# A change to a kernel

A Trainium2 kernel in Tile for eight cores. Each change is traced through the code before it is run; then its result is given, and at the end why.

## The inputs

From the reference program:

~~~python
D_MODEL = 2048
BATCH = 1
SEQ = 256
DEPTH = 1
MEM_TOKENS = 256
HEAD_DIM = 64
N_Q_HEADS = 16
N_KV_HEADS = 4
Q_PER_KV = N_Q_HEADS // N_KV_HEADS
ATTN_WIDTH = N_Q_HEADS * HEAD_DIM
KV_WIDTH = N_KV_HEADS * HEAD_DIM
WINDOW = 128
BLOCK = 128
ROPE_THETA = 10000.0
CONV_WIDTH = 1024
CONV_K = 3
X_HEADS = 4
X_HEAD_DIM = 128
X_WIDTH = X_HEADS * X_HEAD_DIM
FFN_HIDDEN = -(-(8 * D_MODEL) // (3 * 256)) * 256
EPS = 1e-6
IN_SIZES = (ATTN_WIDTH, KV_WIDTH, KV_WIDTH, CONV_WIDTH, CONV_WIDTH, CONV_WIDTH, D_MODEL, D_MODEL)
IN_WIDTH = ATTN_WIDTH + 2 * KV_WIDTH + 3 * CONV_WIDTH + 2 * D_MODEL
kernel_name = "hybrid_gated_swa_shortconv_xattn_block"
_drawn_inputs = setup_float32
def setup_float32(seed: int = 0) -> dict:
    key = jax.random.key(0)
    ks = jax.random.split(key, 20)
    f32 = jnp.float32
    def w(k, shape, fan_in):
        return jax.random.normal(k, shape, f32) * (fan_in ** -0.5)
    def gain(k, shape):
        return 1.0 + 0.01 * jax.random.normal(k, shape, f32)
    return {
        "x": jax.random.normal(ks[0], (BATCH, SEQ, D_MODEL), f32),
        "mem": jax.random.normal(ks[1], (BATCH, MEM_TOKENS, D_MODEL), f32),
        "g_mix": gain(ks[2], (DEPTH, D_MODEL)),
        "w_in": w(ks[3], (DEPTH, D_MODEL, IN_WIDTH), D_MODEL),
        "conv_w": w(ks[4], (DEPTH, CONV_K, CONV_WIDTH), CONV_K),
        "attn_sinks": 0.5 * jax.random.normal(ks[5], (DEPTH, N_Q_HEADS), f32),
        "w_attn_proj": w(ks[6], (DEPTH, ATTN_WIDTH, D_MODEL), ATTN_WIDTH),
        "w_conv_proj": w(ks[7], (DEPTH, CONV_WIDTH, D_MODEL), CONV_WIDTH),
        "w_mix_out": w(ks[8], (DEPTH, D_MODEL, D_MODEL), D_MODEL),
        "g_xattn": gain(ks[9], (DEPTH, D_MODEL)),
        "g_mem": gain(ks[10], (DEPTH, D_MODEL)),
        "w_xq": w(ks[11], (DEPTH, D_MODEL, X_WIDTH), D_MODEL),
        "w_xkv": w(ks[12], (DEPTH, D_MODEL, 2 * X_WIDTH), D_MODEL),
        "w_xo": w(ks[13], (DEPTH, X_WIDTH, D_MODEL), X_WIDTH),
        "g_ffn": gain(ks[14], (DEPTH, D_MODEL)),
        "w_ffn_in": w(ks[15], (DEPTH, D_MODEL, 2 * FFN_HIDDEN), D_MODEL),
        "w_ffn_out": w(ks[16], (DEPTH, FFN_HIDDEN, D_MODEL), FFN_HIDDEN),
        "g_final": gain(ks[17], (D_MODEL,)),
    }
def setup_float32(seed=0):
    import zlib
    import numpy as np
    out = dict(_drawn_inputs(seed))
    spreads = {}
    factors = {'g_mix': 5.835,
     'attn_sinks': 200.0,
     'g_xattn': 64.0,
     'g_mem': 64.0,
     'g_ffn': 200.0,
     'g_final': 179.84}
    for name, (base, spread) in spreads.items():
        noise = np.random.default_rng([zlib.crc32(name.encode()), seed]).standard_normal(out[name].shape)
        drawn = base * np.exp(spread * noise) if base else spread * noise
        out[name] = __import__('jax').numpy.asarray(drawn.astype(out[name].dtype))
    for name, factor in factors.items():
        out[name] = (out[name] * factor).astype(out[name].dtype)
    return out
def setup_inputs():
    return {k: jnp.asarray(v).astype(jnp.bfloat16) for k, v in setup_float32(0).items()}
~~~

## The kernel

This version passes the check below.

~~~python
import numpy as np
from concourse import mybir
import concourse.bass as bass
BF = mybir.dt.bfloat16
F32 = mybir.dt.float32
FH = mybir.dt.float16
FR = mybir.dt.float32r
ACT = mybir.ActivationFunctionType
OP = mybir.AluOpType
AX = mybir.AxisListType
G8 = [list(range(8))]
ALL = ("core_a", "core_b", "hbm")
EPS = 1e-6
def input_shard_spec():
    return {
        "attn_sinks": (None, ALL),
        "conv_w": (None, None, ALL),
        "w_attn_proj": (None, None, ALL),
        "w_conv_proj": (None, None, ALL),
        "w_mix_out": (None, None, ALL),
        "w_xq": (None, ALL, None),
        "w_xkv": (None, None, ALL),
        "w_xo": (None, None, ALL),
        "w_ffn_out": (None, ALL, None),
    }
def _consts():
    inv = 10000.0 ** (-np.arange(32, dtype=np.float64) / 32)
    ang = np.arange(256, dtype=np.float64)[None, :] * inv[:, None]
    cos, sin = np.cos(ang), np.sin(ang)
    c = np.concatenate([cos, cos, cos, cos], 0)
    s = np.concatenate([-sin, sin, -sin, sin], 0)
    pq = np.zeros((128, 128))
    dk = np.zeros((128, 128))
    pk = np.zeros((128, 128))
    for d in range(128):
        pq[d + 32 if d % 64 < 32 else d - 32, d] = 1.0
        e = d % 64
        dk[e, d] = 1.0
        pk[e + 32 if e < 32 else e - 32, d] = 1.0
    k = np.arange(128)
    own = np.where(k[None, :] > k[:, None], 1.0, 0.0)
    prev = np.where(k[None, :] <= k[:, None], 1.0, 0.0)
    return np.eye(128).astype(np.float32), np.concatenate([c, s, pq, dk, pk, prev, own], 1).astype(np.float16)
def kernel(tc, ins, outs):
    nc = tc.nc
    out = outs[0]
    pe, dve, act, pool, sp = nc.tensor, nc.vector, nc.scalar, nc.gpsimd, nc.sync
    pid = sp.partition_id()
    eye_np, const_np = _consts()
    eye_d = nc.inline_tensor(eye_np, name="eye_c")
    const_d = nc.inline_tensor(const_np, name="const_c")
    def dep(after, before):
        tc.add_manual_dep(
            after.ins, before.ins.name,
            mybir.DependencyInfo(mybir.DependencyClass.Sync, mybir.DependencyReason.DATA), reason="")
    with tc.sbuf_pool(name="big", bufs=1) as big, tc.sbuf_pool(name="sm", bufs=1) as sm, \
            tc.psum_pool(name="ps", bufs=8) as pp, \
            tc.manual_schedule(engines={mybir.EngineType.SP, mybir.EngineType.PE,
                                        mybir.EngineType.Activation, mybir.EngineType.DVE}):
        KB = 1024
        def bt(shape, dt, name, off):
            return big.tile(shape, dt, name=name, offset=int(off * KB))
        def st(shape, dt, name, bufs=1, tag=None):
            return sm.tile(shape, dt, name=name, tag=tag or name, bufs=bufs)
        cur = {"ea": 120.0, "eb": 108.0, "ec": 164.0, "rx": 168.0, "ffn": 60.0, "wg": 104.0, "lt": 156.0}
        size = {F32: 4, FR: 4, BF: 2, FH: 2}
        def rt(region, shape, dt, name):
            n = size[dt]
            for d in shape[1:]:
                n *= d
            o = cur[region]
            cur[region] = o + -(-n // 32) * 32 / KB
            return bt(shape, dt, name, o)
        def bank(shape, dt, name):
            return pp.tile(shape, dt, name=name, tag="bank")
        def tmp(name):
            return st([128, 256], F32, name, bufs=6, tag="tmp")
        def tt(eng, o, a, b, op):
            return eng.tensor_tensor(o, a, b, op=op)
        act.preload_act_table_set("natural_log_exp_and_others")
        eye32 = st([128, 128], F32, "eye32")
        pm = st([16, 128], BF, "pm")
        prm = st([67, 128], BF, "prm")
        xn = bt([128, 2, 2048], BF, "xn", 0)
        x_v = ins["x"][0].rearrange("(h p) c -> p h c", p=128)
        def vec(n):
            return (ins[n] if n == "g_final" else ins[n][0]).rearrange("(k p) -> k p", p=128)
        sp.dma_start(out=eye32[:], in_=eye_d[:, :])
        act.dma_start(out=pm[:], in_=vec("g_mix"))
        for c in range(4):
            sp.dma_start(out=xn[:, :, 512 * c:512 * c + 512], in_=x_v[:, :, 512 * c:512 * c + 512])
        w_in = ins["w_in"][0].rearrange("(k p) c -> p k c", p=128)
        wcv = [bt([128, 16, 128], BF, f"wcv{i}", 40 + 4 * i) for i in range(3)]
        wq = bt([128, 16, 128], BF, "wq", 52)
        wkv = bt([128, 16, 128], BF, "wkv", 56)
        wg = bt([128, 2, 16, 256], BF, "wg", 60)
        cst = rt("ea", [128, 1152], FH, "cst")
        sinkb = st([128, 2], BF, "sinkb")
        def ld_conv(i):
            sp.dma_start(out=wcv[i][:], in_=w_in[:, :, bass.ds(pid * 128 + 1536 + 1024 * i, 128)])
        ld_conv(0)
        sp.dma_start(out=wkv[:, :, 0:64], in_=w_in[:, :, bass.ds((pid // 2) * 64 + 1024, 64)])
        sp.dma_start(out=wkv[:, :, 64:128], in_=w_in[:, :, bass.ds((pid // 2) * 64 + 1280, 64)])
        sp.dma_start(out=wq[:], in_=w_in[:, :, bass.ds(pid * 128, 128)])
        sp.dma_start(out=cst[:], in_=const_d[:, :])
        for i, n in enumerate(["g_mem", "g_xattn", "g_ffn", "g_final"]):
            sp.dma_start(out=prm[16 * i:16 * i + 16, :], in_=vec(n))
        sp.dma_start(out=prm[64:67, :], in_=ins["conv_w"][0])
        sp.dma_start(out=sinkb[:], in_=ins["attn_sinks"][0].partition_broadcast(128))
        ld_conv(1)
        ld_conv(2)
        def ld_gate(i):
            for k in range(2):
                sp.dma_start(out=wg[:, i, 8 * k:8 * k + 8, :], in_=w_in[:, 8 * k:8 * k + 8, bass.ds(pid * 256 + 4608 + 2048 * i, 256)])
        ld_gate(0)
        ld_gate(1)
        memn = bt([128, 2, 2048], BF, "memn", 0)
        m_v = ins["mem"][0].rearrange("(h p) c -> p h c", p=128)
        for c in range(2):
            sp.dma_start(out=memn[:, :, 1024 * c:1024 * c + 1024], in_=m_v[:, :, 1024 * c:1024 * c + 1024])
        xon = st([128, 2, 256], BF, "xon")
        sp.dma_start(out=xon[:], in_=x_v[:, :, bass.ds(pid * 256, 256)])
        wcp = bt([128, 8, 256], BF, "wcp", 112)
        wap = bt([128, 8, 256], BF, "wap", 116)
        wxkv = bt([128, 16, 128], BF, "wxkv", 108)
        wmix = bt([128, 16, 256], BF, "wmix", 120)
        mix_v = ins["w_mix_out"][0].rearrange("(k p) c -> p k c", p=128)
        wxq = bt([128, 2, 512], BF, "wxq", 164)
        wxo = bt([128, 4, 256], BF, "wxo", 166)
        w1t = [bt([128, 2, 1408], BF, f"w1t{i}", (40 + 5.5 * i) if i < 3 else (76 + 5.5 * (i - 3))) for i in range(8)]
        w2t = [bt([128, 2048], BF, f"w2t{i}", 4 * i) for i in range(6)]
        f_v = ins["w_ffn_in"][0].rearrange("(k p) (a c) -> p k a c", p=128, a=2)
        def ld(dst, srcv, gate=None):
            d = sp.dma_start(out=dst, in_=srcv)
            if gate is not None:
                dep(d, gate)
        def ld_ffn_in(i, gate=None):
            for a, dst, off, n in ((0, 0, 0, 704), (1, 768, 0, 640), (1, 704, 640, 64)):
                ld(w1t[i][:, :, dst:dst + n], f_v[:, 2 * i:2 * i + 2, a, bass.ds(pid * 704 + off, n)], gate if dst == 0 else None)
        cva = bt([128, 8, 2, 256], BF, "cva", 128)
        ata = bt([128, 8, 256], BF, "ata", 136)
        msa = bt([128, 2, 2, 8, 2, 128], BF, "msa", 140)
        eqr = [rt("rx", [128, 8, 80], F32, f"eqr{h}") for h in range(2)]
        oxa = [rt("rx", [128, 8, 64], BF, f"oxa{h}") for h in range(2)]
        kva = bt([128, 8, 2, 256], BF, "kva", 156)
        u3a = [rt("rx", [128, 8, 258], BF, f"u3a{h}") for h in range(2)]
        ccm = tc.collective(replica_groups=G8, shared_outs=[msa[:], kva[:], cva[:], ata[:]] + [t[:] for t in eqr + oxa + u3a], sems=13)
        cc = ccm.__enter__()
        AG = dict(repeat="R p f -> S p R f")
        A2A = dict(rearrange="R p (S f) -> S p R f", sizes={"S": 8})
        nsem = [0]
        def send(dst, srcv, acq, **kw):
            i = nsem[0]
            nsem[0] += 1
            inc = cc.remote_dma_broadcast_einops(dst, srcv, remote_sem=cc.sems[i], **kw)
            cc.wait_inc(cc.sems[i], inc, acquire=[acq])
        eyeb = st([128, 128], BF, "eyeb")
        eyeh = st([128, 128], FH, "eyeh")
        ones32 = st([128, 128], F32, "ones32")
        epst = st([128, 1], F32, "epst")
        dve.memset(ones32[:], 1.0)
        dve.memset(epst[:], EPS)
        dve.tensor_copy(eyeb[:], eye32[:])
        dve.tensor_copy(eyeh[:], eye32[:])
        pm_ps = bank([128, 16], BF, "pm_ps")
        pe.transpose(pm_ps[:], pm[:], eyeb[0:16, 0:16])
        g_mix = st([128, 16], F32, "g_mix")
        dve.tensor_copy(g_mix[:], pm_ps[:])
        def load_T8(nat, q, g, hi, lo, nm):
            tps = [bank([128, 4, 2, 128], BF, f"{nm}tp{q}{i}") for i in range(2)]
            for k in range(8):
                for h in range(2):
                    kk = 8 * q + k
                    pe.transpose(tps[k % 2][:, k // 2, h, :], nat[:, h, kk * 128:kk * 128 + 128], eyeb[:])
            for k in range(8):
                kk = 8 * q + k
                srcv = tps[k % 2][:, k // 2, :, :].rearrange("p h f -> p (h f)")
                act.activation(hi[:, kk, :], srcv, ACT.Copy, scale=g[:, kk:kk + 1])
                dve.scalar_tensor_tensor(lo[:, kk, :], srcv, g[:, kk:kk + 1], hi[:, kk, :], op0=OP.mult, op1=OP.subtract)
        def rsq(dst, srcv, nm):
            ln = st(list(dst.shape), F32, f"{nm}lnv")
            act.activation(ln[:], srcv, ACT.Ln, scale=1.0 / 2048, bias=epst[:])
            act.activation(dst, ln[:], ACT.Exp, scale=-0.5)
        def diag(r, n, nm):
            dg = tmp(f"{nm}dg")
            for h in range(n):
                dve.tensor_scalar(dg[:, 128 * h:128 * h + 128], eye32[:], r[:, h:h + 1], None, op0=OP.mult)
            return dg
        def row_bcast(dg, n, nm):
            rp = bank([128, 128 * n], F32, f"{nm}rp")
            pe.matmul(rp[:], ones32[:], dg[:, 0:128 * n], start=True, stop=True)
            R = st([128, 128 * n], F32, f"{nm}R")
            act.copy(R[:], rp[:])
            return R
        def sumsq(nat, nm):
            ss = st([128, 2], F32, f"{nm}ss")
            for h in range(2):
                act.activation(nat[:, h, :], nat[:, h, :], ACT.Square, accum_out=ss[:, h:h + 1])
            r = st([128, 2], F32, f"{nm}r")
            rsq(r[:], ss[:], nm)
            return r
        def acc(p, w, u, n0, n):
            for k in range(16):
                mm = pe.matmul(p, w(k), u[:, k, :], start=(n0 + k == 0), stop=(n0 + k == n - 1))
            return mm
        def sigmoid_(t, shape_sl):
            act.activation(t, t, ACT.Exp, scale=-1.0)
            act.activation(t, t, ACT.Ln, bias=1.0)
            act.activation(shape_sl, t, ACT.Exp, scale=-1.0)
        uh = bt([128, 16, 256], FH, "uh", 8)
        ul = bt([128, 16, 256], FH, "ul", 16)
        ur = bt([128, 16, 256], FR, "ur", 24)
        for q in range(2):
            load_T8(xn, q, g_mix, uh, ul, "x")
            for i in range(2):
                ks = slice(8 * q + 4 * i, 8 * q + 4 * i + 4)
                tt(pool, ur[:, ks, :], uh[:, ks, :], ul[:, ks, :], OP.add)
        r1 = sumsq(xn, "x")
        mask = st([128, 256], BF, "mask")
        dve.tensor_scalar(mask[:], cst[:, 896:1152], -1e30, None, op0=OP.mult)
        dg1 = diag(r1, 2, "x")
        z_ps = bank([128, 256], F32, "z_ps")
        acc(z_ps[:], lambda k: wcv[0][:, k, :], uh, 0, 32)
        acc(z_ps[:], lambda k: wcv[0][:, k, :], ul, 16, 32)
        kv_ps = bank([128, 256], F32, "kv_ps")
        acc(kv_ps[:], lambda k: wkv[:, k, :], uh, 0, 16)
        q_ps = bank([128, 256], F32, "q_ps")
        acc(q_ps[:], lambda k: wq[:, k, :], uh, 0, 16)
        R = row_bcast(dg1, 2, "x")
        qraw, kraw = rt("eb", [128, 256], FH, "qraw"), rt("eb", [64, 256], FH, "kraw")
        act.copy(kraw[:], kv_ps[0:64, :])
        act.activation(qraw[:], q_ps[:], ACT.Copy, scale=0.125)
        gb_ps = bank([128, 256], F32, "gb_ps")
        acc(gb_ps[:], lambda k: wcv[1][:, k, :], uh, 0, 32)
        prm_ps = bank([128, 67], BF, "prm_ps")
        pe.transpose(prm_ps[:], prm[:], eyeb[0:67, 0:67])
        kd = bank([128, 2, 256], F32, "kd")
        Pq, Dk, Pk = cst[:, 512:640], cst[:, 640:768], cst[:, 768:896]
        pe.matmul(kd[:, 0, :], Dk[0:64, :], kraw[:], start=True, stop=True)
        pe.matmul(kd[:, 1, :], Pk[0:64, :], kraw[:], start=True, stop=True)
        qrot = bank([128, 256], F32, "qrot")
        pe.matmul(qrot[:], Pq, qraw[:], start=True, stop=True)
        cosR, sinR = rt("ea", [128, 256], F32, "cosR"), rt("ea", [128, 256], F32, "sinR")
        tt(dve, cosR[:], cst[:, 0:256], R[:], OP.mult)
        tt(dve, sinR[:], cst[:, 256:512], R[:], OP.mult)
        vT = rt("eb", [128, 256], BF, "vT")
        tt(dve, vT[64:128, :], kv_ps[64:128, :], R[64:128, :], OP.mult)
        qT, kT = rt("eb", [128, 256], FH, "qT"), rt("eb", [128, 256], FH, "kT")
        t1, t2, t3, t4 = tmp("t1"), tmp("t2"), tmp("t3"), tmp("t4")
        tt(dve, t3[:], kd[:, 0, :], cosR[:], OP.mult)
        tt(dve, t4[:], kd[:, 1, :], sinR[:], OP.mult)
        tt(dve, kT[:], t3[:], t4[:], OP.add)
        tt(dve, t1[:], qraw[:], cosR[:], OP.mult)
        tt(dve, t2[:], qrot[:], sinR[:], OP.mult)
        tt(dve, qT[:], t1[:], t2[:], OP.add)
        zr = rt("ea", [128, 256], F32, "zr")
        tt(dve, zr[:], z_ps[:], R[:], OP.mult)
        prmT = st([128, 67], F32, "prmT")
        act.copy(prmT[:], prm_ps[:])
        g_mem, cw = prmT[:, 0:16], prmT[:, 64:67]
        sk4 = st([128, 2, 2], F32, "sk4")
        act.copy(sk4[:], sinkb[:].unsqueeze(2).broadcast_to([128, 2, 2]))
        sk = sk4[:].rearrange("p a b -> p (a b)")
        acc(gb_ps[:], lambda k: wcv[1][:, k, :], ul, 16, 32)
        vtp = bank([128, 2, 64], BF, "vtp")
        for b in range(2):
            pe.transpose(vtp[:, b, :], vT[64:128, 128 * b:128 * b + 128], eyeb[64:128, 64:128])
        v2 = rt("eb", [128, 2, 2, 64], BF, "v2")
        for b in range(2):
            act.copy(v2[:, :, b, :], vtp[:])
        gc_ps = bank([128, 256], F32, "gc_ps")
        acc(gc_ps[:], lambda k: wcv[2][:, k, :], uh, 0, 32)
        gbr = rt("ea", [128, 256], F32, "gbr")
        tt(dve, gbr[:], gb_ps[:], R[:], OP.mult)
        mx = st([128, 4], F32, "mx")
        S = []
        for h in range(2):
            s = bank([128, 384], F32, f"S{h}")
            S.append(s)
            hs = slice(64 * h, 64 * h + 64)
            pe.matmul(s[:, 0:128], qT[hs, 0:128], kT[hs, 0:128], start=True, stop=False)
            pe.matmul(s[:, 0:128], eyeb[:], mask[:, 128:256], start=False, stop=True)
            pe.matmul(s[:, 128:384], qT[hs, 128:256], kT[hs, :], start=True, stop=False)
            pe.matmul(s[:, 128:384], eyeb[:], mask[:], start=False, stop=True)
            dve.tensor_reduce(mx[:, 2 * h:2 * h + 1], s[:, 0:128], axis=AX.X, op=OP.max)
            dve.tensor_reduce(mx[:, 2 * h + 1:2 * h + 2], s[:, 128:384], axis=AX.X, op=OP.max)
        m4, nm4, dse, es4, sum4, rd4 = [st([128, 4], F32, f"sm{i}") for i in range(6)]
        tt(dve, m4[:], mx[:], sk, OP.max)
        dve.tensor_scalar(nm4[:], m4[:], -1.0, None, op0=OP.mult)
        tt(dve, dse[:], sk, m4[:], OP.subtract)
        acc(gc_ps[:], lambda k: wcv[2][:, k, :], ul, 16, 32)
        P = [rt("ec", [128, 384], FH, f"P{h}") for h in range(2)]
        act.activation(es4[:], dse[:], ACT.Exp)
        for h in range(2):
            for b in range(2):
                sl = slice(0, 128) if b == 0 else slice(128, 384)
                i = 2 * h + b
                act.activation(P[h][:, sl], S[h][:, sl], ACT.Exp, bias=nm4[:, i:i + 1], accum_out=sum4[:, i:i + 1])
        wgr = bt([128, 2, 16, 256], FR, "wgr", 76)
        for k in range(2):
            pool.tensor_copy(wgr[:, 0, 8 * k:8 * k + 8, :], wg[:, 0, 8 * k:8 * k + 8, :])
        for k in range(2):
            pool.tensor_copy(wgr[:, 1, 8 * k:8 * k + 8, :], wg[:, 1, 8 * k:8 * k + 8, :])
        tt(dve, rd4[:], sum4[:], es4[:], OP.add)
        dve.reciprocal(rd4[:], rd4[:])
        PN = [rt("ec", [128, 384], FH, f"PN{h}") for h in range(2)]
        for h in range(2):
            for b in range(2):
                sl = slice(0, 128) if b == 0 else slice(128, 384)
                dve.tensor_scalar(PN[h][:, sl], P[h][:, sl], rd4[:, 2 * h + b:2 * h + b + 1], None, op0=OP.mult)
        cz = rt("ea", [128, 258], F32, "cz")
        pool.memset(cz[:, 0:2], 0.0)
        gcr, y0, y1 = tmp("gcr"), tmp("y0"), tmp("y1")
        tt(dve, gcr[:], gc_ps[:], R[:], OP.mult)
        tt(dve, cz[:, 2:258], zr[:], gcr[:], OP.mult)
        dve.tensor_scalar(y0[:], cz[:, 0:256], cw[:, 0:1], None, op0=OP.mult)
        dve.scalar_tensor_tensor(y1[:], cz[:, 1:257], cw[:, 1:2], y0[:], op0=OP.mult, op1=OP.add)
        dve.scalar_tensor_tensor(y0[:], cz[:, 2:258], cw[:, 2:3], y1[:], op0=OP.mult, op1=OP.add)
        yf = tmp("yf")
        tt(dve, yf[:], y0[:], gbr[:], OP.mult)
        cvs = rt("ec", [128, 2, 256], BF, "cvs")
        dve.tensor_copy(cvs[:, 0, :], yf[:])
        tt(dve, cvs[:, 1, :], yf[:], cvs[:, 0, :], OP.subtract)
        sig = [st([128, 2, 256], F32, f"sig{i}") for i in range(2)]
        gate_mm = []
        g_pss = {}
        def gate(i, j):
            g_ps = g_pss[i, j] = bank([128, 256], F32, f"g_ps{i}{j}")
            gate_mm.append(acc(g_ps[:], lambda k: wgr[:, i, k, 128 * j:128 * j + 128], ur, 0, 16))
        def gate_evac(i, j):
            t = tmp(f"gt{i}{j}")
            tt(dve, t[:], g_pss[i, j][:], R[:], OP.mult)
            dve.tensor_scalar(t[:], t[:], -44.0, None, op0=OP.max)
            sigmoid_(t[:], sig[i][:, j, :])
        send(cva[:].rearrange("p r a f -> p r (a f)"), cvs[:].rearrange("p a f -> p (a f)"), cva[:], **AG)
        gate(0, 0)
        pT_ps = bank([128, 6, 128], FH, "pT_ps")
        for h in range(2):
            for j in range(3):
                pe.transpose(pT_ps[:, 3 * h + j, :], PN[h][:, 128 * j:128 * j + 128], eyeh[:])
        pT = st([128, 6, 128], FH, "pT")
        act.copy(pT[:], pT_ps[:])
        gate(1, 0)
        o_ps = bank([128, 2, 256], F32, "o_ps")
        v2f = v2[:].rearrange("p a b f -> p a (b f)")
        for h in range(2):
            pe.matmul(o_ps[:, h, 0:128], v2f[:, 0, :], pT[:, 3 * h, :], start=True, stop=True)
            pe.matmul(o_ps[:, h, 128:256], v2f[:, 0, :], pT[:, 3 * h + 1, :], start=True, stop=False)
            pe.matmul(o_ps[:, h, 128:256], v2f[:, 1, :], pT[:, 3 * h + 2, :], start=False, stop=True)
        ats = rt("eb", [128, 256], BF, "ats")
        act.copy(ats[0:64, :], o_ps[0:64, 0, :])
        act.copy(ats[64:128, :], o_ps[64:128, 1, :])
        send(ata[:], ats[:], ata[:], **AG)
        gate(0, 1)
        gate_evac(0, 0)
        gate_evac(1, 0)
        mT = bt([128, 16, 256], FR, "mT", 8)
        for q in range(2):
            mtp = [bank([128, 4, 2, 128], BF, f"mtp{q}{i}") for i in range(2)]
            for i in range(2):
                for k in range(4):
                    for h in range(2):
                        kk = 8 * q + 4 * i + k
                        pe.transpose(mtp[i][:, k, h, :], memn[:, h, kk * 128:kk * 128 + 128], eyeb[:])
                act.copy(mT[:, 8 * q + 4 * i:8 * q + 4 * i + 4, :], mtp[i][:].rearrange("p k h f -> p k (h f)"))
            if q == 0:
                gate(1, 1)
                gate_evac(0, 1)
        gate_evac(1, 1)
        xo_ps = bank([128, 2, 2, 128], BF, "xo_ps")
        for e in range(2):
            for h in range(2):
                pe.transpose(xo_ps[:, h, e, :], xon[:, h, 128 * e:128 * e + 128], eyeb[:])
        xo = st([128, 2, 2, 128], BF, "xo")
        act.copy(xo[:], xo_ps[:])
        gown = st([128, 3, 2], F32, "gown")
        pidv = dve.partition_id()
        for i in range(3):
            dve.tensor_copy(gown[:, i, :], prmT[:, bass.ds(pidv * 2 + 16 + 16 * i, 2)])
        ld(wcp[:], ins["w_conv_proj"][0].rearrange("(k p) c -> p k c", p=128))
        ld(wap[:], ins["w_attn_proj"][0].rearrange("(k p) c -> p k c", p=128))
        ld(wxkv[:], ins["w_xkv"][0].rearrange("(k p) c -> p k c", p=128))
        for i in range(2):
            ld(wmix[:, 8 * i:8 * i + 8, :], mix_v[:, 8 * i:8 * i + 8, :], gate_mm[2])
        ld(wxq[:], ins["w_xq"][0].rearrange("(k p) c -> p k c", p=128))
        ld(wxo[:], ins["w_xo"][0].rearrange("(k p) c -> p k c", p=128))
        ld_ffn_in(0, gate_mm[3])
        msp = [rt("wg", [128, 2, 2, 128], BF, f"msp{h}") for h in range(2)]
        mark = {}
        def proj(h, j):
            tk = slice(128 * h, 128 * h + 128)
            js = slice(128 * j, 128 * j + 128)
            yy = bank([128, 2, 128], F32, f"yy{h}{j}")
            for a in range(2):
                for k in range(8):
                    mm = pe.matmul(yy[:, 1, :], wcp[:, k, js], cva[:, k, a, tk], start=(a == 0 and k == 0), stop=(a == 1 and k == 7))
                    mark.setdefault(f"proj{h}{j}", mm)
            for k in range(8):
                pe.matmul(yy[:, 0, :], wap[:, k, js], ata[:, k, tk], start=(k == 0), stop=(k == 7))
            a1, a2, a3 = [tmp(f"a{i}{h}{j}") for i in range(3)]
            tt(dve, a1[:, 0:128], yy[:, 1, :], sig[1][:, j, tk], OP.mult)
            tt(dve, a2[:, 0:128], yy[:, 0, :], sig[0][:, j, tk], OP.mult)
            tt(dve, a3[:, 0:128], a1[:, 0:128], a2[:, 0:128], OP.add)
            dve.tensor_copy(msp[h][:, j, 0, :], a3[:, 0:128])
            tt(dve, msp[h][:, j, 1, :], a3[:, 0:128], msp[h][:, j, 0, :], OP.subtract)
            send(msa[:, h, j].rearrange("p r a t -> p r (a t)"), msp[h][:, j].rearrange("p a t -> p (a t)"), msa[:, h, j], **AG)
        wkr = bt([128, 16, 128], FR, "wkr", 32)
        for k in range(16):
            pool.tensor_scalar(wkr[:, k, :], wxkv[:, k, :], g_mem[:, k:k + 1], None, op0=OP.mult)
        def kv_mm():
            p = bank([128, 256], F32, "kvx_ps")
            acc(p[:], lambda k: wkr[:, k, :], mT, 0, 16)
            dgm = diag(sumsq(memn, "m"), 2, "m")
            Rm = row_bcast(dgm, 2, "m")
            kvf = tmp("kvf")
            tt(dve, kvf[:], p[:], Rm[:], OP.mult)
            kvs = st([128, 2, 256], BF, "kvs")
            dve.tensor_copy(kvs[:, 0, :], kvf[:])
            tt(dve, kvs[:, 1, :], kvf[:], kvs[:, 0, :], OP.subtract)
            send(kva[:].rearrange("p r a f -> p r (a f)"), kvs[:].rearrange("p a f -> p (a f)"), kva[:], **AG)
        vx = rt("wg", [128, 2, 4, 128], BF, "vx")
        def v_nat():
            for m in range(2):
                vt_ps = bank([128, 4, 128], BF, f"vt_ps{m}")
                for h in range(4):
                    pe.transpose(vt_ps[:, h, :], kva[:, 4 + h, 0, 128 * m:128 * m + 128], eyeb[:])
                act.copy(vx[:, m, :, :], vt_ps[:])
        h1 = [rt("ffn", [128, 2, 128], F32, f"h1{h}") for h in range(2)]
        qhl = [st([128, 2, 4, 32], BF, f"qhl{h}") for h in range(2)]
        srq = [rt("ffn", [128, 4, 32], F32, f"srq{h}") for h in range(2)]
        for h in range(2):
            pool.memset(qhl[h][:], 0.0)
            pool.memset(srq[h][:], 1.0)
        mps = [None, None]
        def mix(h, e, js=(0, 1)):
            if e == 0 and js[0] == 0:
                mps[h] = bank([128, 2, 128], F32, f"mp{h}")
            n = 16 * js[0]
            for j in js:
                for r in range(8):
                    for a in range(2):
                        mm = pe.matmul(mps[h][:, e, :], wmix[:, 2 * r + j, 128 * e:128 * e + 128], msa[:, h, j, r, a, :],
                                       start=(n == 0), stop=(n == 31))
                        mark.setdefault(f"mix{h}{e}", mm)
                        n += 1
        u2s = [rt("ffn", [128, 2, 2, 128], BF, f"u2{h}") for h in range(2)]
        eqs = [bt([128, 8, 5, 16], F32, f"eqs{h}", 57) for h in range(2)]
        def mk_u2(h):
            u2, u2f, sq = u2s[h], tmp(f"u2f{h}"), tmp(f"sq2{h}")
            u2v = u2f[:].rearrange("p (e t) -> p e t", e=2)
            for e in range(2):
                tt(dve, h1[h][:, e, :], mps[h][:, e, :], xo[:, h, e, :], OP.add)
                dve.tensor_scalar(u2v[:, e, :], h1[h][:, e, :], gown[:, 0, e:e + 1], None, op0=OP.mult)
                dve.tensor_copy(u2[:, 0, e, :], u2v[:, e, :])
                tt(dve, u2[:, 1, e, :], u2v[:, e, :], u2[:, 0, e, :], OP.subtract)
                act.activation(sq[:, 128 * e:128 * e + 128], h1[h][:, e, :], ACT.Square)
            tt(dve, eqs[h][:, :, 4, :], sq[:, 0:128].rearrange("p (s t) -> p s t", s=8), sq[:, 128:256].rearrange("p (s t) -> p s t", s=8), OP.add)
        def xq(h):
            qp = bank([128, 4, 128], F32, f"qp{h}")
            for g in range(4):
                n = 0
                for e in range(2):
                    for a in range(2):
                        pe.matmul(qp[:, g, :], wxq[:, e, 128 * g:128 * g + 128], u2s[h][:, a, e, :], start=(n == 0), stop=(n == 3))
                        n += 1
            act.copy(eqs[h][:, :, 0:4, :].rearrange("p s g t -> p g s t"), qp[:].rearrange("p g (s t) -> p g s t", s=8))
            send(eqr[h][:], eqs[h][:].rearrange("p s g t -> p (s g t)"), eqr[h][:], **A2A)
        sc = 128 ** -0.5
        h2 = [rt("ffn", [128, 2, 128], F32, f"h2{h}") for h in range(2)]
        pxs = [rt("ffn", [128, 256], BF, f"pxn{h}") for h in range(2)]
        def scores(h):
            qs = st([128, 5, 16], F32, f"qs{h}")
            dve.tensor_reduce(qs[:].rearrange("p g t -> p (g t)"), eqr[h][:].rearrange("p r f -> p f r"), axis=AX.X, op=OP.add)
            dve.tensor_copy(qhl[h][:, 0, :, 0:16], qs[:, 0:4, :])
            act.copy(srq[h][:, :, 0:16], qs[:, 4:5, :].broadcast_to([128, 4, 16]))
            tt(dve, qhl[h][:, 1, :, 0:16], qs[:, 0:4, :], qhl[h][:, 0, :, 0:16], OP.subtract)
            sx = bank([128, 256], F32, f"sx{h}")
            r2_ps = bank([128, 1], F32, f"r2_ps{h}")
            for n, (a, b) in enumerate(((0, 0), (0, 1), (1, 0))):
                for g in range(4):
                    mm = pe.matmul(sx[32 * g:32 * g + 32, :], qhl[h][:, a, g, :], kva[:, g, b, :], start=(n == 0), stop=(n == 2),
                                   tile_position=(0, 32 * g), skip_group_check=True)
                    mark.setdefault(f"sx{h}", mm)
            pe.matmul(r2_ps[:], srq[h][:].rearrange("p g t -> p (g t)"), ones32[:, 0:1], start=True, stop=True)
            scl = st([128, 1], F32, f"scl{h}")
            rsq(scl[:], r2_ps[:], f"r2{h}")
            mxx, nmx, smx, rdx = [st([128, 1], F32, f"mx{i}{h}") for i in range(4)]
            dve.tensor_reduce(mxx[:], sx[:], axis=AX.X, op=OP.max)
            dve.tensor_scalar(scl[:], scl[:], sc, None, op0=OP.mult)
            dve.tensor_scalar(nmx[:], mxx[:], scl[:], -1.0, op0=OP.mult, op1=OP.mult)
            px = st([128, 256], F32, f"px{h}", tag="px")
            act.activation(px[:], sx[:], ACT.Exp, scale=scl[:], bias=nmx[:], accum_out=smx[:])
            dve.reciprocal(rdx[:], smx[:])
            dve.tensor_scalar(pxs[h][:], px[:], rdx[:], None, op0=OP.mult)
        def xattn_o(h):
            pxT_ps = bank([128, 2, 128], BF, f"pxT_ps{h}")
            for m in range(2):
                pe.transpose(pxT_ps[:, m, :], pxs[h][:, 128 * m:128 * m + 128], eyeb[:])
            pxT = rt("ffn", [128, 2, 128], BF, f"pxT{h}")
            dve.tensor_copy(pxT[:], pxT_ps[:])
            ox_ps = bank([128, 4, 16], F32, f"ox_ps{h}")
            for g in range(4):
                for m in range(2):
                    pe.matmul(ox_ps[:, g, :], vx[:, m, g, :], pxT[:, m, 32 * g:32 * g + 16], start=(m == 0), stop=(m == 1))
            ox = st([128, 4, 16], BF, f"ox{h}")
            dve.tensor_copy(ox[:], ox_ps[:])
            send(oxa[h][:], ox[:].rearrange("p g t -> p (g t)"), oxa[h][:], **AG)
        u3s = [rt("ffn", [128, 258], BF, f"u3s{h}") for h in range(2)]
        h2b = [rt("ffn", [128, 2, 128], BF, f"h2b{h}") for h in range(2)]
        def xo_mm(h):
            y_ps = bank([128, 2, 128], F32, f"y_ps{h}")
            for e in range(2):
                for g in range(4):
                    mm = pe.matmul(y_ps[:, e, :], wxo[:, g, 128 * e:128 * e + 128],
                                   oxa[h][:].rearrange("p r (g t) -> p g r t", g=4)[:, g], start=(g == 0), stop=(g == 3))
                    mark.setdefault(f"xo{h}", mm)
            sq = tmp(f"sq3{h}")
            r3_ps = bank([128, 1], F32, f"r3_ps{h}")
            for e in range(2):
                es = slice(128 * e, 128 * e + 128)
                tt(dve, h2[h][:, e, :], h1[h][:, e, :], y_ps[:, e, :], OP.add)
                act.activation(sq[:, es], h2[h][:, e, :], ACT.Square)
                dve.tensor_scalar(u3s[h][:, es], h2[h][:, e, :], gown[:, 1, e:e + 1], None, op0=OP.mult)
                pe.matmul(r3_ps[:], sq[:, es], ones32[:, 0:1], start=(e == 0), stop=(e == 1))
            dve.tensor_copy(u3s[h][:, 256:257], r3_ps[:])
            tt(dve, u3s[h][:, 257:258], r3_ps[:], u3s[h][:, 256:257], OP.subtract)
            send(u3a[h][:], u3s[h][:], u3a[h][:], **AG)
        hid = rt("ffn", [128, 2, 6, 128], BF, "hid")
        R3 = [None, None]
        dg3 = [None, None]
        def mk_R3a(h):
            ss1 = st([128, 1], F32, f"ss1{h}")
            dve.tensor_reduce(ss1[:], u3a[h][:, :, 256:258], axis=AX.XY, op=OP.add)
            r3 = st([128, 1], F32, f"r3{h}")
            rsq(r3[:], ss1[:], f"r3{h}")
            dg3[h] = diag(r3, 1, f"r3{h}")
        def mk_R3b(h):
            R3[h] = row_bcast(dg3[h], 1, f"r3{h}")
        pgs = {}
        def ffn_mm(h, c2, parts=(0, 1, 2, 3)):
            if (h, c2) not in pgs:
                pgs[h, c2] = bank([128, 2, 2, 128], F32, f"pgu{h}{c2}")
            pgu = pgs[h, c2]
            for part in parts:
                i, a = part // 2, part % 2
                c = 2 * c2 + i
                if c == 5 and a == 1:
                    continue
                off = 640 if c == 5 else 768 * a + 128 * c
                for k in range(16):
                    mm = pe.matmul(pgu[:, a, i, :], w1t[k // 2][:, k % 2, off:off + 128],
                                   u3a[h][:, k // 2, (k % 2) * 128:(k % 2) * 128 + 128], start=(k == 0), stop=(k == 15))
                    mark.setdefault(f"ffn{h}{c2}", mm)
        def ffn_act(h, c2):
            pgu, R3h = pgs[h, c2], R3[h]
            a_, e_ = tmp(f"fa{h}{c2}"), tmp(f"fe{h}{c2}")
            av, ev = [t[:].rearrange("p (i t) -> p i t", i=2) for t in (a_, e_)]
            if c2 < 2:
                tt(dve, av, pgu[:, 0], R3h[:].unsqueeze(1).broadcast_to([128, 2, 128]), OP.mult)
                dve.tensor_scalar(e_[:], a_[:], -44.0, None, op0=OP.max)
                sigmoid_(e_[:], e_[:])
                tt(dve, a_[:], a_[:], pgu[:, 1].rearrange("p i t -> p (i t)"), OP.mult)
                tt(dve, hid[:, h, 2 * c2:2 * c2 + 2, :], av, ev, OP.mult)
            else:
                ub = rt("ffn", [64, 128], F32, f"ub{h}")
                act.copy(ub[:], pgu[64:128, 0, 1, :])
                for i, n in ((0, 128), (1, 64)):
                    tt(dve, av[0:n, i, :], pgu[0:n, 0, i, :], R3h[0:n, :], OP.mult)
                    dve.tensor_scalar(ev[0:n, i, :], av[0:n, i, :], -44.0, None, op0=OP.max)
                    sigmoid_(ev[0:n, i, :], ev[0:n, i, :])
                    tt(dve, av[0:n, i, :], av[0:n, i, :], pgu[:, 1, 0, :] if i == 0 else ub[:], OP.mult)
                    tt(dve, hid[0:n, h, 4 + i, :], av[0:n, i, :], ev[0:n, i, :], OP.mult)
        pool.memset(hid[64:128, :, 5, :], 0.0)
        proj(0, 0)
        proj(0, 1)
        ld_ffn_in(1, mark["proj00"])
        ld_ffn_in(2, mark["proj01"])
        kv_mm()
        ld_ffn_in(3, mark["proj01"])
        mix(0, 0)
        mix(0, 1)
        mk_u2(0)
        proj(1, 0)
        ld_ffn_in(4, mark["mix00"])
        xq(0)
        proj(1, 1)
        ld_ffn_in(5, mark["mix01"])
        v_nat()
        scores(0)
        ld_ffn_in(6, mark["proj11"])
        mix(1, 0)
        xattn_o(0)
        ld_ffn_in(7, mark["mix10"])
        mix(1, 1, (0,))
        xo_mm(0)
        mix(1, 1, (1,))
        mk_u2(1)
        xq(1)
        ffn_mm(0, 0, (0, 1))
        scores(1)
        ffn_mm(0, 0, (2, 3))
        mk_R3a(0)
        xattn_o(1)
        ffn_mm(0, 1, (0,))
        mk_R3b(0)
        ffn_act(0, 0)
        ffn_mm(0, 1, (1,))
        xo_mm(1)
        ffn_mm(0, 1, (2, 3))
        ffn_act(0, 1)
        ffn_mm(0, 2)
        pool.memset(w2t[5][64:128, :], 0.0)
        for c in range(6):
            nr = 128 if c < 5 else 64
            ld(w2t[c][0:nr, :], ins["w_ffn_out"][0, 128 * c:128 * c + nr, :], mark["ffn02"] if c == 0 else None)
        ffn_act(0, 2)
        ffn_mm(1, 0)
        mk_R3a(1)
        ffn_mm(1, 1, (0, 1))
        mk_R3b(1)
        ffn_act(1, 0)
        ffn_mm(1, 1, (2, 3))
        ffn_act(1, 1)
        ffn_mm(1, 2)
        ffn_act(1, 2)
        ccm.__exit__(None, None, None)
        fp = [bt([128, 2, 8, 128], BF, f"fp{h}", 128 + 4 * h) for h in range(2)]
        fr = [bt([128, 2, 8, 128], BF, f"fr{h}", 140 + 4 * h) for h in range(2)]
        oa = [bt([128, 8, 258], BF, f"oa{h}", 108 + 4.5 * h) for h in range(2)]
        nsem[0] = 0
        ccm = tc.collective(replica_groups=G8, shared_outs=[t[:] for t in fr + oa], sems=6)
        cc = ccm.__enter__()
        on = [rt("lt", [128, 258], BF, f"on{h}") for h in range(2)]
        y4 = [rt("lt", [128, 2, 128], BF, f"y4{h}") for h in range(2)]
        for h in range(2):
            pool.tensor_copy(h2b[h][:], h2[h][:])
        def out_part(h, e, qs=(0, 1)):
            for q in qs:
                mp = bank([128, 4, 128], F32, f"fo{h}{e}{q}")
                for i in range(4):
                    dt = (q * 4 + i) * 2 + e
                    for k in range(6):
                        pe.matmul(mp[:, i, :], w2t[k][:, 128 * dt:128 * dt + 128], hid[:, h, k, :], start=(k == 0), stop=(k == 5))
                tt(dve, fp[h][:, e, 4 * q:4 * q + 4, :], mp[:], R3[h][:].unsqueeze(1).broadcast_to([128, 4, 128]), OP.mult)
            if qs[-1] == 1:
                send(fr[h][:, e], fp[h][:, e].rearrange("p s t -> p (s t)"), fr[h][:, e], **A2A)
        fin, sq4 = {}, {}
        def fin_a(h, e):
            fs = bank([128, 128], F32, f"fs{h}{e}")
            pe.matmul(fs[:], eyeb[:], h2b[h][:, e, :], start=True, stop=False)
            for r in range(8):
                pe.matmul(fs[:], eyeb[:], fr[h][:, e, r, :], start=False, stop=(r == 7))
            sq4[h, e] = tmp(f"sq4{h}{e}")
            act.activation(sq4[h, e][:, 0:128], fs[:], ACT.Square)
            dve.tensor_scalar(y4[h][:, e, :], fs[:], gown[:, 2, e:e + 1], None, op0=OP.mult)
        def fin_b(h, e):
            if e == 0:
                fin[h] = (bank([128, 2, 128], BF, f"yT_ps{h}"), bank([128, 1], F32, f"r4_ps{h}"))
            yT_ps, r4_ps = fin[h]
            pe.matmul(r4_ps[:], sq4[h, e][:, 0:128], ones32[:, 0:1], start=(e == 0), stop=(e == 1))
            pe.transpose(yT_ps[:, e, :], y4[h][:, e, :], eyeb[:])
            if e == 1:
                act.copy(on[h][:, 0:256], yT_ps[:].rearrange("p e d -> p (e d)"))
                dve.tensor_copy(on[h][:, 256:257], r4_ps[:])
                tt(dve, on[h][:, 257:258], r4_ps[:], on[h][:, 256:257], OP.subtract)
                send(oa[h][:], on[h][:], oa[h][:], **AG)
        def store_half(h):
            ss1 = st([128, 1], F32, f"s41{h}")
            dve.tensor_reduce(ss1[:], oa[h][:, :, 256:258], axis=AX.XY, op=OP.add)
            r4 = st([128, 1], F32, f"r4{h}")
            rsq(r4[:], ss1[:], f"r4{h}")
            res = bt([128, 8, 256], BF, f"res{h}", 117.5 + 4 * h)
            dve.tensor_scalar(res[:, 0:5], oa[h][:, 0:5, 0:256], r4[:], None, op0=OP.mult)
            act.activation(res[:, 5:8], oa[h][:, 5:8, 0:256], ACT.Copy, scale=r4[:])
            sp.dma_start(out=out[0, 128 * h:128 * h + 128, :], in_=res[:].rearrange("p r d -> p (r d)"))
        out_part(0, 0)
        out_part(0, 1)
        out_part(1, 0)
        fin_a(0, 0)
        fin_a(0, 1)
        out_part(1, 1, (0,))
        fin_b(0, 0)
        fin_b(0, 1)
        out_part(1, 1, (1,))
        fin_a(1, 0)
        fin_b(1, 0)
        fin_a(1, 1)
        fin_b(1, 1)
        store_half(0)
        ccm.__exit__(None, None, None)
        store_half(1)
~~~

## The check

Each version is built for the chip and then run in the instruction-level simulator with its race detector on. The run must end, and the outputs must be finite and agree with the reference within bounds. A version can fail by a data race, a semaphore race, a deadlock, NaN or inf, wrong values, a read of memory that it has not written, or a refusal by the build. The simulator fills memory that was never written with NaN and refuses most reads of bytes that still belong to an earlier tile. Tile gives a tile its slot at its first write; tiles of one tag take their slots in the order in which the code first writes them, while other ready work may be reordered; a deadlock over slots is found when the kernel is built.

## Change 1, to the kernel above

~~~diff
--- before.py
+++ after.py
@@ -62,7 +62,7 @@
             return big.tile(shape, dt, name=name, offset=int(off * KB))
         def st(shape, dt, name, bufs=1, tag=None):
             return sm.tile(shape, dt, name=name, tag=tag or name, bufs=bufs)
-        cur = {"ea": 120.0, "eb": 108.0, "ec": 164.0, "rx": 168.0, "ffn": 60.0, "wg": 104.0, "lt": 156.0}
+        cur = {"ea": 120.0, "eb": 56.5, "ec": 164.0, "rx": 168.0, "ffn": 60.0, "wg": 104.0, "lt": 156.0}
         size = {F32: 4, FR: 4, BF: 2, FH: 2}
         def rt(region, shape, dt, name):
             n = size[dt]
@@ -127,13 +127,16 @@
         mix_v = ins["w_mix_out"][0].rearrange("(k p) c -> p k c", p=128)
         wxq = bt([128, 2, 512], BF, "wxq", 164)
         wxo = bt([128, 4, 256], BF, "wxo", 166)
-        w1t = [bt([128, 2, 1408], BF, f"w1t{i}", (40 + 5.5 * i) if i < 3 else (76 + 5.5 * (i - 3))) for i in range(8)]
+        w1t = [bt([128, 2, 1408], BF, f"w1t{i}", (40, 45.5, 51)[i] if i < 3 else (76 + 5.5 * (i - 3))) for i in range(8)]
         w2t = [bt([128, 2048], BF, f"w2t{i}", 4 * i) for i in range(6)]
         f_v = ins["w_ffn_in"][0].rearrange("(k p) (a c) -> p k a c", p=128, a=2)
         def ld(dst, srcv, gate=None):
             d = sp.dma_start(out=dst, in_=srcv)
             if gate is not None:
                 dep(d, gate)
+        ld(wcp[:], ins["w_conv_proj"][0].rearrange("(k p) c -> p k c", p=128))
+        ld(wap[:], ins["w_attn_proj"][0].rearrange("(k p) c -> p k c", p=128))
+        ld(wxkv[:], ins["w_xkv"][0].rearrange("(k p) c -> p k c", p=128))
         def ld_ffn_in(i, gate=None):
             for a, dst, off, n in ((0, 0, 0, 704), (1, 768, 0, 640), (1, 704, 640, 64)):
                 ld(w1t[i][:, :, dst:dst + n], f_v[:, 2 * i:2 * i + 2, a, bass.ds(pid * 704 + off, n)], gate if dst == 0 else None)
@@ -355,6 +358,7 @@
         gate_evac(0, 0)
         gate_evac(1, 0)
         mT = bt([128, 16, 256], FR, "mT", 8)
+        wkr = bt([128, 16, 128], FR, "wkr", 48)
         for q in range(2):
             mtp = [bank([128, 4, 2, 128], BF, f"mtp{q}{i}") for i in range(2)]
             for i in range(2):
@@ -366,6 +370,8 @@
             if q == 0:
                 gate(1, 1)
                 gate_evac(0, 1)
+                for k in range(16):
+                    dve.tensor_scalar(wkr[:, k, :], wxkv[:, k, :], g_mem[:, k:k + 1], None, op0=OP.mult)
         gate_evac(1, 1)
         xo_ps = bank([128, 2, 2, 128], BF, "xo_ps")
         for e in range(2):
@@ -377,14 +383,10 @@
         pidv = dve.partition_id()
         for i in range(3):
             dve.tensor_copy(gown[:, i, :], prmT[:, bass.ds(pidv * 2 + 16 + 16 * i, 2)])
-        ld(wcp[:], ins["w_conv_proj"][0].rearrange("(k p) c -> p k c", p=128))
-        ld(wap[:], ins["w_attn_proj"][0].rearrange("(k p) c -> p k c", p=128))
-        ld(wxkv[:], ins["w_xkv"][0].rearrange("(k p) c -> p k c", p=128))
         for i in range(2):
-            ld(wmix[:, 8 * i:8 * i + 8, :], mix_v[:, 8 * i:8 * i + 8, :], gate_mm[2])
+            ld(wmix[:, 8 * i:8 * i + 8, :], mix_v[:, 8 * i:8 * i + 8, :], gate_mm[3])
         ld(wxq[:], ins["w_xq"][0].rearrange("(k p) c -> p k c", p=128))
         ld(wxo[:], ins["w_xo"][0].rearrange("(k p) c -> p k c", p=128))
-        ld_ffn_in(0, gate_mm[3])
         msp = [rt("wg", [128, 2, 2, 128], BF, f"msp{h}") for h in range(2)]
         mark = {}
         def proj(h, j):
@@ -404,12 +406,12 @@
             dve.tensor_copy(msp[h][:, j, 0, :], a3[:, 0:128])
             tt(dve, msp[h][:, j, 1, :], a3[:, 0:128], msp[h][:, j, 0, :], OP.subtract)
             send(msa[:, h, j].rearrange("p r a t -> p r (a t)"), msp[h][:, j].rearrange("p a t -> p (a t)"), msa[:, h, j], **AG)
-        wkr = bt([128, 16, 128], FR, "wkr", 32)
-        for k in range(16):
-            pool.tensor_scalar(wkr[:, k, :], wxkv[:, k, :], g_mem[:, k:k + 1], None, op0=OP.mult)
         def kv_mm():
             p = bank([128, 256], F32, "kvx_ps")
-            acc(p[:], lambda k: wkr[:, k, :], mT, 0, 16)
+            mm_kv = acc(p[:], lambda k: wkr[:, k, :], mT, 0, 16)
+            mark["kv"] = mm_kv
+            return p
+        def kv_fin(p):
             dgm = diag(sumsq(memn, "m"), 2, "m")
             Rm = row_bcast(dgm, 2, "m")
             kvf = tmp("kvf")
@@ -560,6 +562,7 @@
                 dve.tensor_scalar(e_[:], a_[:], -44.0, None, op0=OP.max)
                 sigmoid_(e_[:], e_[:])
                 tt(dve, a_[:], a_[:], pgu[:, 1].rearrange("p i t -> p (i t)"), OP.mult)
+                tt(dve, av, av, R3h[:].unsqueeze(1).broadcast_to([128, 2, 128]), OP.mult)
                 tt(dve, hid[:, h, 2 * c2:2 * c2 + 2, :], av, ev, OP.mult)
             else:
                 ub = rt("ffn", [64, 128], F32, f"ub{h}")
@@ -569,25 +572,28 @@
                     dve.tensor_scalar(ev[0:n, i, :], av[0:n, i, :], -44.0, None, op0=OP.max)
                     sigmoid_(ev[0:n, i, :], ev[0:n, i, :])
                     tt(dve, av[0:n, i, :], av[0:n, i, :], pgu[:, 1, 0, :] if i == 0 else ub[:], OP.mult)
+                    tt(dve, av[0:n, i, :], av[0:n, i, :], R3h[0:n, :], OP.mult)
                     tt(dve, hid[0:n, h, 4 + i, :], av[0:n, i, :], ev[0:n, i, :], OP.mult)
         pool.memset(hid[64:128, :, 5, :], 0.0)
         proj(0, 0)
         proj(0, 1)
-        ld_ffn_in(1, mark["proj00"])
-        ld_ffn_in(2, mark["proj01"])
-        kv_mm()
+        kvp = kv_mm()
         ld_ffn_in(3, mark["proj01"])
         mix(0, 0)
+        ld_ffn_in(0, mark["kv"])
+        kv_fin(kvp)
         mix(0, 1)
+        ld_ffn_in(4, mark["mix00"])
         mk_u2(0)
         proj(1, 0)
-        ld_ffn_in(4, mark["mix00"])
+        ld_ffn_in(5, mark["mix01"])
         xq(0)
         proj(1, 1)
-        ld_ffn_in(5, mark["mix01"])
+        ld_ffn_in(1, mark["proj10"])
         v_nat()
         scores(0)
-        ld_ffn_in(6, mark["proj11"])
+        ld_ffn_in(2, mark["proj11"])
+        ld_ffn_in(6, mark["sx0"])
         mix(1, 0)
         xattn_o(0)
         ld_ffn_in(7, mark["mix10"])
@@ -641,7 +647,8 @@
                     dt = (q * 4 + i) * 2 + e
                     for k in range(6):
                         pe.matmul(mp[:, i, :], w2t[k][:, 128 * dt:128 * dt + 128], hid[:, h, k, :], start=(k == 0), stop=(k == 5))
-                tt(dve, fp[h][:, e, 4 * q:4 * q + 4, :], mp[:], R3[h][:].unsqueeze(1).broadcast_to([128, 4, 128]), OP.mult)
+                act.copy(fp[h][:, e, 4 * q:4 * q + 2, :], mp[:, 0:2, :])
+                dve.tensor_copy(fp[h][:, e, 4 * q + 2:4 * q + 4, :], mp[:, 2:4, :])
             if qs[-1] == 1:
                 send(fr[h][:, e], fp[h][:, e].rearrange("p s t -> p (s t)"), fr[h][:, e], **A2A)
         fin, sq4 = {}, {}
@@ -670,9 +677,12 @@
             r4 = st([128, 1], F32, f"r4{h}")
             rsq(r4[:], ss1[:], f"r4{h}")
             res = bt([128, 8, 256], BF, f"res{h}", 117.5 + 4 * h)
-            dve.tensor_scalar(res[:, 0:5], oa[h][:, 0:5, 0:256], r4[:], None, op0=OP.mult)
-            act.activation(res[:, 5:8], oa[h][:, 5:8, 0:256], ACT.Copy, scale=r4[:])
-            sp.dma_start(out=out[0, 128 * h:128 * h + 128, :], in_=res[:].rearrange("p r d -> p (r d)"))
+            dve.tensor_scalar(res[:, 0:4], oa[h][:, 0:4, 0:256], r4[:], None, op0=OP.mult)
+            act.activation(res[:, 4:6], oa[h][:, 4:6, 0:256], ACT.Copy, scale=r4[:])
+            pool.tensor_scalar(res[:, 6:8], oa[h][:, 6:8, 0:256], r4[:], None, op0=OP.mult)
+            for i in range(2):
+                sp.dma_start(out=out[0, 128 * h:128 * h + 128, 1024 * i:1024 * i + 1024],
+                             in_=res[:, 4 * i:4 * i + 4].rearrange("p r d -> p (r d)"))
         out_part(0, 0)
         out_part(0, 1)
         out_part(1, 0)
@@ -683,9 +693,9 @@
         fin_b(0, 1)
         out_part(1, 1, (1,))
         fin_a(1, 0)
+        store_half(0)
         fin_b(1, 0)
         fin_a(1, 1)
         fin_b(1, 1)
-        store_half(0)
         ccm.__exit__(None, None, None)
         store_half(1)
~~~

### Trace

1. The hunks in order.
- `cur["eb"]` moves from 108.0 to 56.5 KiB.
- The `w1t` offsets are rewritten as (40, 45.5, 51), the same numbers as `40 + 5.5*i`.
- The `wcp`, `wap` and `wxkv` loads move up to just after `xon`, before the collective.
- `wkr` moves from 32 to 48 KiB. Its 16 scalings go from Pool to DVE, inside the `mT` loop at q == 0.
- The `wmix` gate becomes `gate_mm[3]`, and the `w1t0` load moves later.
- `kv_mm` is split into `kv_mm` and `kv_fin`; the bank `kvx_ps` is held between them.
- `ffn_act` multiplies by `R3h` once more.
- The `w1t` loads get a new order and new gates.
- `out_part` evacuates with ACT and DVE copies in place of a multiply by `R3`.
- `store_half` is split over DVE, ACT and Pool with two stores, and `store_half(0)` moves before `fin_b(1, 0)`.

2. Region eb. Its tiles are 512 bytes per partition each: qraw 56.5, kraw 57, vT 57.5, qT 58, kT 58.5, v2 59, ats 59.5, ending at 60. The ffn region begins at 60 and `w1t2` ends at 56.5, so both borders just touch. Underneath lies `wkv` (56 to 60). Could `kraw` overwrite weights still in use? `act.copy(kraw[:], kv_ps[0:64, :])` needs the last matmul that reads `wkv`. `qraw` needs `q_ps`, whose matmuls follow those on PE, and matmuls complete in program order. Tile also tracks the overlap. No fault here.

3. `eqs0` and `eqs1` at 57 take 8*5*16*4 = 2560 bytes, up to 59.5. They now lie over kraw, vT, qT, kT and v2. The first write is in `mk_u2(0)`; v2's last reader is the `o_ps` matmuls, before any `proj`. `ats`, the source of a send, starts at 59.5 and is not touched.

4. The early loads. `wxkv` is 108 to 112, `wcp` 112 to 116, `wap` 116 to 120. With eb gone, is anything live there beforehand? wgr ends at 108 (76 + 32) and ea starts at 120. Nothing else precedes, so the loads need only their place on the SP queue, behind `memn`, which waits for ACT's `sumsq(xn, "x")`. That wait depends on no DVE work that follows `wxkv`, so no cycle arises.

5. `wkr` at 48 to 56 (16*128*4 = 8 KiB) covers `wcv2` (48 to 52) and `wq` (52 to 56). Their last readers are the `gc_ps` and `q_ps` accumulations, both far earlier on PE. The new writer on DVE reads `wxkv` (loaded, step 4) and `g_mem = prmT[:, 0:16]`, written by `act.copy(prmT[:], prm_ps[:])`. A BF input, an F32 [P,1] scalar and an FR output in SBUF are legal for VectorE. Later tiles over it are `w1t1` (45.5 to 51) and `w1t2` (51 to 56.5): their loads now carry `mark["proj10"]` and `mark["proj11"]`, PE marks after `kv_mm()`. The old loads at `proj00` and `proj01` stood before `kv_mm`; those calls are gone. `w1t0` ends at 45.5, outside `wkr`.

6. Every mark must exist when used. `gate_mm` is appended in the order (0,0), (1,0), (0,1), (1,1), and (1,1) is traced in the q == 0 trip, so index 3 exists. `kv` is set in `kv_mm`; `mix00` and `mix01` precede loads 4 and 5; `proj10` and `proj11` precede loads 1 and 2; `sx0` is set in `scores(0)`. The loads issued are 3, 0, 4, 5, 1, 2, 6, 7, all eight, before `ffn_mm(0, 0)`.

7. SP now waits for `sx0`, which needs `eqr0` from all cores. Could that close a cycle? What it needs (`xq(0)`, `kv_fin`, their sends) stands earlier in program order, and none of it needs `w1t6`. `kvx_ps` is held over `mix(0,0)` only; `mp0` and `mrp` take further banks of eight. `memn` is squared in `kv_fin` after the PE transposes that read it, a tracked order. Send order remains cva, ata, msa00, msa01, kva, so 13 semaphores still fit.

8. Algebra of R3. Before, the gate was scaled and the up half got its factor after the down projection. Now `av*up*R3h*sigmoid` goes into `hid`. In both places the token lies on the free axis, and `R3h` is the same row in every partition, so the factor commutes with the contraction over the hidden units. The c2 == 2 branch uses `R3h[0:n, :]`, matching `av[0:n, i, :]`, for n = 128 and 64. `mk_R3b(h)` precedes each `ffn_act(h, ...)`. The only change is where bf16 rounding occurs.

9. `out_part`: `act.copy(... mp[:, 0:2, :])` and `dve.tensor_copy(... mp[:, 2:4, :])` read one PSUM bank from two engines with no data dependency. By the Trainium skill's PSUM page even read against read on one bank and quadrant collides. Is it ordered? Both reads are of one tile, `mp`, and Tile serialises any same-bank pair of two engines within a tensor. `fin_a` holds the same pair on `fs` (ACT Square, DVE multiply). The halves 4q..4q+2 and 4q+2..4q+4 fill `fp` for q = 0 and 1 before the send.

10. `store_half`: 0:4 on DVE, 4:6 on ACT, 6:8 on Pool cover eight ranks. Pool reads `oa` and `r4` and writes `res`, all SBUF. Store i takes ranks 4i..4i+3 into columns 1024i..1024i+1023, consistent with 256 columns per rank. `res0` is 117.5 to 121.5; oa1 ends below 117, so no overlap.

11. The earlier `store_half(0)` makes DVE and ACT wait for `oa0` ahead of `fin_a(1, 1)`. Each core sends `oa0` in `fin_b(0, 1)`, already earlier in its program, and that send needs only `fr0`, sent earlier still. No core's `oa0` depends on another's `fin_a(1, 1)`. The acquire on `oa[h][:]` is named in `send`, so Tile knows the write the Pool read follows.

12. Weighing: the riskiest new accesses are the two-engine read of `mp`, closed by Tile's same-bank ordering within one tensor, and `wkr` at 48, closed by the later `w1t1` and `w1t2` loads behind `mark["proj10"]` and `mark["proj11"]`. No fault was followed to a failure. The forecast is a pass; the residual doubt is in Tile's handling of the collective around the moved store.

Verdict before the run: it passes the check (chance of passing: 84 in 100).

### Result

The version passed the check.

## Why change 1 passed

A near version read memory that it had not written, or went out of bounds:

~~~text
concourse.bass_interp.WorkerFailure: Worker process crashed during simulation: 1 (exit code 1), 2 (exit code 1), 3 (exit code 1), 4 (exit code 1), 5 (exit code 1), 6 (exit code 1), 7 (exit code 1), 8 (exit code 1)
Worker 1 raised RuntimeError: Attempt to read data for sbuf tensor wxkv_150 (id: 22) accessed memory that's potentially conflicting with
- qraw_351 (line 62, id: 64)
(The other workers' errors are in this exception's `raised`, and on stderr.)
~~~

From that version to this one:

~~~diff
--- before.py
+++ after.py
@@ -63,5 +63,5 @@
         def st(shape, dt, name, bufs=1, tag=None):
             return sm.tile(shape, dt, name=name, tag=tag or name, bufs=bufs)
-        cur = {"ea": 120.0, "eb": 108.0, "ec": 164.0, "rx": 168.0, "ffn": 60.0, "wg": 104.0, "lt": 156.0}
+        cur = {"ea": 120.0, "eb": 56.5, "ec": 164.0, "rx": 168.0, "ffn": 60.0, "wg": 104.0, "lt": 156.0}
         size = {F32: 4, FR: 4, BF: 2, FH: 2}
         def rt(region, shape, dt, name):
@@ -135,4 +135,7 @@
             if gate is not None:
                 dep(d, gate)
+        ld(wcp[:], ins["w_conv_proj"][0].rearrange("(k p) c -> p k c", p=128))
+        ld(wap[:], ins["w_attn_proj"][0].rearrange("(k p) c -> p k c", p=128))
+        ld(wxkv[:], ins["w_xkv"][0].rearrange("(k p) c -> p k c", p=128))
         def ld_ffn_in(i, gate=None):
             for a, dst, off, n in ((0, 0, 0, 704), (1, 768, 0, 640), (1, 704, 640, 64)):
@@ -381,7 +384,4 @@
         for i in range(3):
             dve.tensor_copy(gown[:, i, :], prmT[:, bass.ds(pidv * 2 + 16 + 16 * i, 2)])
-        ld(wcp[:], ins["w_conv_proj"][0].rearrange("(k p) c -> p k c", p=128))
-        ld(wap[:], ins["w_attn_proj"][0].rearrange("(k p) c -> p k c", p=128))
-        ld(wxkv[:], ins["w_xkv"][0].rearrange("(k p) c -> p k c", p=128))
         for i in range(2):
             ld(wmix[:, 8 * i:8 * i + 8, :], mix_v[:, 8 * i:8 * i + 8, :], gate_mm[3])
~~~

The place most easily broken is the early read of `wxkv`, now made by `dve.tensor_scalar(wkr[:, k, :], wxkv[:, k, :], ...)` in the q == 0 trip. In the near version `ld(wxkv[:], ...)` still stood after that trip, below the `gown` copies, and region eb began at 108.0. So when the code read `wxkv` (108 to 112 KiB), it had not been loaded and its bytes up to 111.5 belonged to eb tiles. `qraw`, first in eb, is 512 bytes at 108 to 108.5. The message names that pair, a read of `wxkv_150` against `qraw_351`; the reading instruction is not named, but this scaling is the only code that reads `wxkv`.

Two edits close it together. The load now precedes the collective, so `wxkv` is written before it is read. `cur["eb"]` is 56.5, so no eb tile lands on 108 to 112 in between; moving the load alone would leave the first write of `qraw` in the code between the load and the read, and Tile would make that write wait for the read (not run). The new eb ends exactly at 60, over dead `wkv` and between `w1t2` (ends 56.5) and ffn.

In the earlier passing kernel eb also lay at 108, but the Pool scaling was written after the load, which was written after the attention code. The rule is the checker's: most reads of bytes that still belong to another tile are refused, this one among them; it comes from the message and the stated check.

The trace in hindsight. Steps 2, 4 and 5 decided it together: eb at 56.5 to 60, nothing else live over 108 to 120, and the scaling reading `wxkv` "(loaded, step 4)". Step 12 ranked `mp` and `wkr` as riskiest and passed over `wxkv`, the place the near version broke. The pass settles in the simulator the residual doubt about the moved `store_half(0)` and the SP wait on `sx0`; it settles nothing about the chip, where the two-engine read of `mp` rests on Tile's same-bank ordering.

To carry over. When a consumer of a weight tile at a fixed offset is moved earlier, check that its load is written before it and that no tile whose first write stands between load and read shares those bytes if the read must itself come after that write, which Tile makes wait for the read.
